# A change to a kernel

A Trainium2 kernel in Tile. Each change is traced through the code before it is run; then its result is given, and at the end why.

## The inputs

From the reference program:

~~~python
D_MODEL = 1024
BATCH = 1
SEQ = 256
DEPTH = 2
PLE_DIM = 256
BLOCK = 128
EPS = 1e-6
ROPE_THETA = 10000.0
MLA_HEADS = 8
MLA_Q_LORA = 384
MLA_KV_LORA = 256
MLA_NOPE = 64
MLA_ROPE = 32
MLA_V = 64
MLA_IN = MLA_Q_LORA + MLA_KV_LORA + MLA_ROPE
MLA_OUT = MLA_HEADS * MLA_V
DIFF_HEADS = 4
DIFF_QK = 64
DIFF_V = 2 * DIFF_QK
DIFF_QK_W = DIFF_HEADS * 2 * DIFF_QK
DIFF_IN = 2 * DIFF_QK_W + DIFF_HEADS * DIFF_V
DIFF_OUT = DIFF_HEADS * DIFF_V
SB_HEADS = 8
SB_DIM = 64
SB_W = SB_HEADS * SB_DIM
SB_IN = 3 * SB_W
SB_OUT = SB_W
D_IN = MLA_IN + DIFF_IN + SB_IN
N_BRANCH = 3
D_FF = 2816
kernel_name = "hybrid_mla_diff_stickbreak_macaron_ple"
~~~

The reference program's inputs, by name, type and shape:

~~~text
x: float32 [1, 256, 1024]
p: float32 [2, 1, 256, 256]
g_ffn1: float32 [2, 1024]
w1_a: float32 [2, 1024, 2816]
w3_a: float32 [2, 1024, 2816]
w2_a: float32 [2, 2816, 1024]
g_mix: float32 [2, 1024]
w_in: float32 [2, 1024, 3744]
g_cq: float32 [2, 384]
g_ckv: float32 [2, 256]
w_uq: float32 [2, 384, 768]
w_ukv: float32 [2, 256, 1024]
lambda_q1: float32 [2, 64]
lambda_k1: float32 [2, 64]
lambda_q2: float32 [2, 64]
lambda_k2: float32 [2, 64]
g_subln: float32 [2, 128]
w_o_mla: float32 [2, 512, 1024]
w_o_diff: float32 [2, 512, 1024]
w_o_sb: float32 [2, 512, 1024]
w_branch_gate: float32 [2, 1024, 3072]
w_out: float32 [2, 1024, 1024]
g_ffn2: float32 [2, 1024]
w1_b: float32 [2, 1024, 2816]
w3_b: float32 [2, 1024, 2816]
w2_b: float32 [2, 2816, 1024]
g_ple: float32 [2, 1024]
w_ple_gate: float32 [2, 1024, 1024]
w_ple_proj: float32 [2, 256, 1024]
g_final: float32 [1024]
~~~

## The kernel

This version passes the check below. Parts that the changes do not touch are left out, as marked.

~~~python
import math
from contextlib import ExitStack
import concourse.bass as bass
import concourse.tile as tile
from concourse import mybir
from concourse._compat import with_exitstack
F32 = mybir.dt.float32
F32R = mybir.dt.float32r
AF = mybir.ActivationFunctionType
ALU = mybir.AluOpType
PSUM = bass.MemoryType.PSUM
P = 128
L = 2
S = 256
TB = S // P
D = 1024
KT = D // P
FF = 2816
FC = 256
NFC = FF // FC
EPS = 1e-6
NEG = -1.0e30
MLA_H, DIFF_H, SB_H = 8, 4, 8
ROPE_T = 10000.0
SLOPE = [2.0 ** (-8.0 * (j + 1) / DIFF_H) for j in range(DIFF_H)]
U = 1024
@with_exitstack
def trunk(ctx: ExitStack, tc: tile.TileContext, a: dict, out: bass.AP):
    nc = tc.nc
    V, A, G, PE = nc.vector, nc.scalar, nc.gpsimd, nc.tensor
    cp = ctx.enter_context(tc.tile_pool(name="cp", bufs=1))
    wp = ctx.enter_context(tc.tile_pool(name="wp", bufs=1))
    sp = ctx.enter_context(tc.tile_pool(name="sp", bufs=6))
    ps = ctx.enter_context(tc.tile_pool(name="ps", bufs=2, space=PSUM))
    n_tile = [0]
    def nm(s):
        n_tile[0] += 1
        return f"{s}_{n_tile[0]}"
    def const(name, shape):
        t = cp.tile(shape, F32, tag=name, name=name)
        tc.keep_in_program_order(nc.sync.dma_start(t, a[name]))
        return t
    cp.tile([P, 96], F32, tag="pad", name="pad")
    xhi = cp.tile([P, TB, KT, P], F32R, tag="xhi", name="xhi")
    xlo = cp.tile([P, TB, KT, P], F32R, tag="xlo", name="xlo")
    h = [cp.tile([P, D], F32, tag=f"h{tb}", name=f"h{tb}") for tb in range(TB)]
    cp.tile([P, 32], F32, tag="pad2", name="pad2")
    A.preload_act_table_set("silu_and_others")
    gcol = cp.tile([P, L, 4, KT], F32, tag="gcol", name="gcol")
# ... lines 50 to 54 left out
    ones = cp.tile([P, P], F32, tag="ones", name="ones")
    G.memset(ones, 1.0)
    nones = cp.tile([P, P], F32R, tag="nones", name="nones")
    A.mul(nones, ones, -1.0)
    mhalf = cp.tile([P, 1], F32, tag="mhalf", name="mhalf")
    G.memset(mhalf, -0.5)
    def load(src, n=U, pool=None, step=U):
        raw = wp.tile([P, U], F32, tag="raw", name=nm("raw"), bufs=4)
        if pool is None:
            hi = wp.tile([P, U], F32R, tag="whi", name=nm("whi"), bufs=7)
            lo = wp.tile([P, U], F32R, tag="wlo", name=nm("wlo"), bufs=7)
        else:
            hi = pool.tile([P, U], F32R, tag="whi", name=nm("whi"), bufs=4)
            lo = pool.tile([P, U], F32R, tag="wlo", name=nm("wlo"), bufs=4)
        for i in range(0, n, step):
            c = slice(i, min(i + step, n))
            nc.sync.dma_start(raw[:, c], src[:, c])
            A.copy(hi[:, c], raw[:, c])
            V.tensor_tensor(out=lo[:, c], in0=raw[:, c], in1=hi[:, c].bitcast(F32), op=ALU.subtract)
        return hi, lo
    def split_w(w):
        hi = wp.tile([P, U], F32R, tag="whi", name=nm("whi"), bufs=7)
        lo = wp.tile([P, U], F32R, tag="wlo", name=nm("wlo"), bufs=7)
        split_T(w, hi, lo)
        return hi, lo
    def behind(ins, table):
        order = mybir.DependencyInfo(mybir.DependencyClass.NoSync, mybir.DependencyReason.DATA)
        tc.add_manual_dep(ins.ins, table.ins.name, order, reason="behind")
    def mm3(o, lhs, rhs, first, last, **more):
        PE.matmul(o, lhs[0], rhs[0], start=first, stop=False, **more)
        PE.matmul(o, lhs[0], rhs[1], start=False, stop=False, **more)
        PE.matmul(o, lhs[1], rhs[0], start=False, stop=last, **more)
    def bank(tag, bufs):
        return ps.tile([P, 512], F32, tag=tag, name=nm(tag), bufs=bufs)
    def bank_mm():
        return bank("mm", 2)
    def bank_tr():
        return bank("tr", 2)
    def bank_acc():
        return bank("acc", 4)
    def x_at(tb, kt):
        return xhi[:, tb, kt, :], xlo[:, tb, kt, :]
    def small(name, w=1):
        return sp.tile([P, w], F32, tag=f"sm{w}", name=nm(name), bufs=12)
    def scratch():
        return sp.tile([P, 512], F32, tag="xg", name=nm("xg"), bufs=2)
    def rsqrt_mean(ss, d):
        m = small("ms")
        G.tensor_scalar(out=m, in0=ss, scalar1=1.0 / d, scalar2=EPS, op0=ALU.mult, op1=ALU.add)
        r = sp.tile([P, 1], F32, tag="rr", name=nm("r"), bufs=24)
        G.tensor_tensor(out=r, in0=m, in1=mhalf, op=ALU.pow)
        return r
    def split_T(t, hi, lo):
        A.copy(hi, t)
        V.tensor_tensor(out=lo, in0=t, in1=hi.bitcast(F32), op=ALU.subtract)
    def split_g(src, hi, lo, g):
        A.activation(hi, src, AF.Copy, scale=g)
        V.scalar_tensor_tensor(
            out=lo, in0=src, scalar=g, in1=hi.bitcast(F32), op0=ALU.mult, op1=ALU.subtract,
        )
    def norm_T(tb, g):
        for n in range(2):
            t = bank_tr()
            for j in range(4):
                k = 4 * n + j
                PE.transpose(t[:, j * P : (j + 1) * P], h[tb][:, k * P : (k + 1) * P], ident)
            xg = scratch()
            x4 = xg.rearrange("p (j t) -> p j t", j=4)
            gb = g[:, 4 * n : 4 * n + 4, None].to_broadcast([P, 4, P])
            V.tensor_tensor(out=x4, in0=t.rearrange("p (j t) -> p j t", j=4), in1=gb, op=ALU.mult)
            split_T(x4, xhi[:, tb, 4 * n : 4 * n + 4, :], xlo[:, tb, 4 * n : 4 * n + 4, :])
    def norm_r(tb, cuts=(0, 512, D)):
        n = len(cuts) - 1
        ss = small("ss", n)
        for i in range(n):
            junk = sp.tile([P, 512], F32, tag="junk", name=nm("junk"), bufs=1)
            w = cuts[i + 1] - cuts[i]
            A.activation(junk[:, :w], h[tb][:, cuts[i] : cuts[i + 1]], AF.Square, accum_out=ss[:, i : i + 1])
        part = ss[:, 0:1]
        for i in range(1, n - 1):
            t = small("ss1")
            G.tensor_tensor(out=t, in0=part, in1=ss[:, i : i + 1], op=ALU.add)
            part = t
        t = small("ss1")
        G.tensor_scalar(out=t, in0=part, scalar1=1.0 / D, scalar2=EPS, op0=ALU.mult, op1=ALU.add)
        m = small("ms")
        G.tensor_scalar(out=m, in0=ss[:, n - 1 : n], scalar1=1.0 / D, scalar2=t, op0=ALU.mult, op1=ALU.add)
        rr = sp.tile([P, 1], F32, tag="rr", name=nm("r"), bufs=24)
        G.tensor_tensor(out=rr, in0=m, in1=mhalf, op=ALU.pow)
        return rr
    pend = []
    def settle():
        while pend:
            pend.pop()()
    def ffn(li, w13, w2, r, g, first=False, aside=None):
        nonlocal ident
        with tc.tile_pool(name=nm("fp"), bufs=3) as fp:
            def wtile():
                return fp.tile([P, U], F32, tag="wr", name=nm("wr"), bufs=12)
            def t512(name):
                return fp.tile([P, 512], F32, tag="t512", name=nm(name), bufs=5)
            if first:
                un0 = start(wtile)
            acc = []
            ffT = {}
            opened = {}
            prs = {}
            def up(c, un, bank, then=None):
                os = []
                for tb in range(TB):
                    o = bank()
                    for kt in range(KT):
                        w = [x[:, (kt % 2) * 512 : (kt % 2) * 512 + 512] for x in un[kt // 2]]
                        mm3(o, x_at(tb, kt), w, kt == 0, kt == KT - 1)
                        if kt == 1:
                            settle()
                    os.append(o)
                    if r is not None:
                        gated(c, tb, o, r[tb])
                    if tb == 0 and then is not None:
                        then()
                return os
            def up_unit(c, i, os):
                un = load(w13[li, c, i])
                if i == 0:
                    os.extend(bank_mm() for _ in range(TB))
                for tb in range(TB):
                    for kt in (2 * i, 2 * i + 1):
                        w = [x[:, (kt % 2) * 512 : (kt % 2) * 512 + 512] for x in un]
                        mm3(os[tb], x_at(tb, kt), w, kt == 0, kt == KT - 1)
                if i == 3:
                    for tb in range(TB):
                        gated(c, tb, os[tb], r[tb])
            def gated(c, tb, o, scale):
                act = fp.tile([P, FC], F32, tag="act", name=nm("act"), bufs=2)
                A.activation(act, o[:, :FC], AF.Silu, scale=scale)
                pr = fp.tile([P, FC], F32, tag="pr", name=nm("pr"), bufs=6)
                V.scalar_tensor_tensor(
                    out=pr, in0=o[:, FC:], scalar=scale, in1=act, op0=ALU.mult, op1=ALU.mult
                )
                prs[c, tb] = pr
            def turn(c):
                fhi = fp.tile([P, 2, S], F32R, tag="fhi", name=nm("fhi"), bufs=4)
                flo = fp.tile([P, 2, S], F32R, tag="flo", name=nm("flo"), bufs=4)
                ffT[c] = (fhi, flo)
                t = bank_tr()
                for tb in range(TB):
                    for j in range(2):
                        PE.transpose(
                            t[:, j * S + tb * P : j * S + (tb + 1) * P], prs[c, tb][:, j * P : (j + 1) * P], ident
                        )
                split_T(t.rearrange("p (j t) -> p j t", j=2), fhi, flo)
            def down(c, j, w, tb, n):
                kt = 2 * c + j
                f = [x[:, j, tb * P : (tb + 1) * P] for x in ffT[c]]
                mm3(acc[2 * tb + n], f, [x[:, n * 512 : (n + 1) * 512] for x in w], kt == 0, kt == 2 * NFC - 1)
            def down_unit(c, j):
                w = load(w2[li, 2 * c + j])
                for tb in range(TB):
                    for n in range(2):
                        down(c, j, w, tb, n)
            fx = {1: [x[:, 0, 0:4, :] for x in (xhi, xlo)], 2: [x[:, 0, 4:8, :] for x in (xhi, xlo)]}
            def x_forms():
                rho = small("rho")
                V.reciprocal(rho, r[0])
                V.tensor_tensor(out=rho, in0=rho, in1=r[1], op=ALU.mult)
                dg = scratch()[:, :P]
                V.tensor_scalar_mul(dg, ident, rho)
                o = bank_tr()
                PE.matmul(o[:, :P], ones, dg, start=True, stop=True)
                rb = fp.tile([P, P], F32, tag="rb", name=nm("rb"), bufs=1)
                A.copy(rb, o[:, :P])
                ts = [wtile() for _ in range(3)]
                a10, a11, a00, a01, s1 = [ts[i // 2][:, (i % 2) * 512 : (i % 2) * 512 + 512] for i in range(5)]
                yield
                def v4(t):
                    return t.rearrange("p (j t) -> p j t", j=4)
                def sub(out, a, b):
                    V.tensor_tensor(out=out, in0=a, in1=b, op=ALU.subtract)
                def quarter(t):
                    q = [fp.tile([P, 4, P], F32R, tag=f"q{i}", name=nm("q"), bufs=5) for i in range(2)]
                    split_T(v4(t), *q)
                    return q
                def whole(t, tb, n):
                    c = slice(4 * n, 4 * n + 4)
                    V.tensor_tensor(
                        out=v4(t), in0=xhi[:, tb, c, :].bitcast(F32), in1=xlo[:, tb, c, :].bitcast(F32), op=ALU.add
                    )
                    if tb:
                        V.tensor_tensor(out=v4(t), in0=v4(t), in1=rb[:, None, :].to_broadcast([P, 4, P]), op=ALU.mult)
                whole(a10, 1, 0)
                whole(a11, 1, 1)
                sub(s1, a10, a11)
                fx[5] = quarter(s1)
                yield
                whole(a00, 0, 0)
                whole(a01, 0, 1)
                sub(s1, s1, a00)
                V.tensor_tensor(out=a01, in0=a01, in1=s1, op=ALU.add)
                fx[3] = quarter(a01)
                yield
                fx[6] = quarter(s1)
                sub(a10, a00, a10)
                fx[7] = quarter(a10)
                fx[4] = quarter(a11)
                yield
            ORDER = (1, 2, 5, 3, 6, 7, 4)
            def pair(c, bank):
                t = {q: [wtile() for _ in range(2)] for q in "xywz"}
                fw = {}
                quarters = {"x": (0, 0), "y": (1, 0), "w": (0, 1), "z": (1, 1)}
                def at(q, u):
                    kh, nh = quarters[q]
                    return w13[li, c + nh, 2 * kh + u]
                def fetch(q):
                    for u in range(2):
                        nc.sync.dma_start(t[q][u], at(q, u))
                def add(q, other):
                    for u in range(2):
                        V.tensor_tensor(out=t[q][u], in0=t[q][u], in1=t[other][u], op=ALU.add)
                def plus(q, other):
                    for u in range(2):
                        nc.gpsimd.dma_start(t[q][u], at(other, u), accum_op=ALU.add)
                def form(i):
                    if i == 1:
                        add("x", "w")
                    elif i == 2:
                        add("x", "z")
                    elif i == 3:
                        plus("w", "z")
                    else:
                        add("y", "x")
                def make(i):
                    fw[i] = [split_w(w) for w in t[{1: "x", 2: "y", 5: "x", 3: "z", 6: "x", 7: "w", 4: "y"}[i]]]
                def product(o, i, start=False):
                    for kt in range(4):
                        m = [y[:, (kt % 2) * 512 : (kt % 2) * 512 + 512] for y in fw[i][kt // 2]]
                        mm3(o, [y[:, kt, :] for y in fx[i]], m, start and kt == 0, kt == 3, skip_group_check=True)
                def sum_(out, a, b, op=ALU.add):
                    V.tensor_tensor(out=out, in0=a, in1=b, op=op)
                def products():
                    o = bank()
                    product(o, 1, True)
                    m1 = t512("m1")
                    A.copy(m1, o)
                    yield
                    product(o, 2)
                    gated(c, 0, o, r[0])
                    yield
                    o = bank()
                    product(o, 5, True)
                    c5 = t512("c5")
                    A.copy(c5, o)
                    yield
                    product(o, 3)
                    v = t512("v")
                    A.copy(v, o)
                    yield
                    o = bank()
                    product(o, 6, True)
                    u2 = t512("u2")
                    sum_(u2, o, m1)
                    sum_(v, v, u2, ALU.subtract)
                    gated(c + 1, 0, v, r[0])
                    yield
                    product(o, 7)
                    sum_(m1, o, m1)
                    sum_(c5, c5, m1, ALU.subtract)
                    gated(c + 1, 1, c5, r[0])
                    yield
                    o = bank()
                    product(o, 4, True)
                    sum_(m1, o, m1)
                    gated(c, 1, m1, r[0])
                    yield
                return make, fetch, form, products()
            def block(now, plan, then=None):
                make, _, form, ps = now
                following = None
                k = 0
                for kind, *arg in plan:
                    if kind == "S":
                        if k < 6:
                            make(ORDER[k + 1])
                        if k < 4:
                            form((1, 2, 3, 4)[k])
                        if then is not None:
                            if k == 2:
                                following = pair(*then)
                                following[1]("x")
                            elif k == 3:
                                following[1]("y")
                            elif k == 4:
                                following[1]("w")
                            elif k == 5:
                                following[1]("z")
                            elif k == 6:
                                following[0](1)
                        next(ps)
                        k += 1
                    elif kind == "P":
                        up_unit(*arg, opened.setdefault(arg[0], []))
                    elif kind == "D":
                        down_unit(*arg)
                    elif kind == "F":
                        next(forms, None)
                    else:
                        turn(*arg)
                return following
            forms = x_forms()
            os0 = up(0, un0 if first else [load(w13[li, 0, i]) for i in range(4)], bank_mm)
            wg = pair(5, bank_tr)
            un = []
            for i in range(4):
                un.append(load(w13[li, 1, i]))
                if first and i < 2:
                    load_h(i)
                if not first and i > 0:
                    wg[1]("xyw"[i - 1])
            if first:
                ident = const("ident", [P, P])
                r = [norm_r(tb) for tb in range(TB)]
                for tb, o in enumerate(os0):
                    gated(0, tb, o, r[tb])
                for q in "xyw":
                    wg[1](q)
                up(1, un, bank_acc, lambda: next(forms))
            else:
                for _ in forms:
                    pass
                up(1, un, bank_mm)
            wg[1]("z")
            acc.extend(bank_acc() for _ in range(4))
            turn(0)
            wg[0](1)
            if first:
                later()
            wg = block(wg, [
                ("P", 2, 0), ("F",), ("S",), ("D", 0, 0), ("F",), ("S",), ("P", 2, 1), ("F",), ("S",),
                ("D", 0, 1), ("P", 2, 2), ("S",), ("T", 1), ("P", 2, 3), ("S",), ("P", 3, 0), ("S",),
                ("P", 3, 1), ("D", 1, 0), ("S",), ("T", 2),
            ], (7, bank_tr))
            wg = block(wg, [
                ("S",), ("P", 3, 2), ("T", 6), ("D", 1, 1), ("T", 5), ("S",), ("P", 3, 3), ("D", 2, 0), ("S",),
                ("P", 4, 0), ("D", 2, 1), ("S",), ("T", 3), ("P", 4, 1), ("D", 6, 0), ("S",), ("D", 6, 1),
                ("S",), ("D", 5, 0), ("S",),
            ], (9, bank_tr))
            if aside is not None:
                aside()
            block(wg, [
                ("S",), ("D", 5, 1), ("T", 8), ("P", 4, 2), ("T", 7), ("S",), ("D", 3, 0), ("P", 4, 3), ("S",),
                ("D", 3, 1), ("S",), ("D", 8, 0), ("S",), ("D", 8, 1), ("T", 4), ("S",), ("D", 7, 0), ("S",),
                ("D", 7, 1), ("T", 10),
            ])
            block((None, None, None, iter(())), [
                ("D", 4, 0), ("T", 9), ("D", 4, 1),
            ])
            un = {(c, j): load(w2[li, 2 * c + j]) for c in (9, 10) for j in range(2)}
            ro = []
            for tb in range(TB):
                for n in range(2):
                    for c, j in un:
                        down(c, j, un[c, j], tb, n)
                    hn = h[tb][:, n * 512 : (n + 1) * 512]
                    V.scalar_tensor_tensor(
                        out=hn, in0=acc[2 * tb + n], scalar=0.5, in1=hn, op0=ALU.mult, op1=ALU.add
                    )
                    if tb == 1 and n == 0:
                        norm_T(0, g)
                ro.append(norm_r(tb))
            pend.append(lambda: norm_T(1, g))
            return ro
    def mixer(li, r, g_next):
        with tc.tile_pool(name=nm("xp"), bufs=1) as xp, tc.tile_pool(name=nm("tp"), bufs=2) as tp:
            HALF = (slice(0, P), slice(P, 3 * P))
            TOK = (slice(0, P), slice(P, 2 * P))
            made = {}
            def make_rbc():
                rbc = xp.tile([P, S], F32, tag="rbc", name=nm("rbc"))
                o = bank_tr()
                for tb in range(TB):
                    dg = scratch()[:, :P]
                    V.tensor_scalar_mul(dg, ident, r[tb])
                    PE.matmul(o[:, TOK[tb]], ones, dg, start=True, stop=True)
                A.copy(rbc, o[:, :S])
                made["rbc"] = rbc
            def make_lam():
                dots = small("dots", 2)
                j64 = sp.tile([P, 64], F32, tag="j64", name=nm("j64"), bufs=2)
                for i in range(2):
                    V.tensor_tensor(out=j64, in0=lamv[:, li, 2 * i, :], in1=lamv[:, li, 2 * i + 1, :], op=ALU.mult)
                    V.reduce_sum(dots[:, i : i + 1], j64, axis=mybir.AxisListType.X)
                ex = small("ex", 2)
                A.activation(ex, dots, AF.Exp)
                lam = sp.tile([P, 1], F32, tag="lam", name=nm("lam"), bufs=2)
                lam_init = 0.8 - 0.6 * math.exp(-0.3 * li)
                V.scalar_tensor_tensor(
                    out=lam, in0=ex[:, 0:1], scalar=lam_init, in1=ex[:, 1:2], op0=ALU.add, op1=ALU.subtract
                )
                gs = sp.tile([P, 1], F32, tag="gs", name=nm("gs"), bufs=2)
                V.tensor_scalar_mul(gs, gsub[:, li : li + 1], 1.0 - lam_init)
                made["lam"], made["gs"] = lam, gs
            def qk_proj(base, name):
                t = made[name] = xp.tile([P, 8, S], F32, tag="w0" if base else "w2", name=nm(name))
                for i in range(8):
                    w = load(a["wqk"][li, base + i])
                    o = bank_mm()
                    for kt in range(KT):
                        wl = [x[:, kt * P : (kt + 1) * P] for x in w]
                        xr = [xhi[:, :, kt, :], xlo[:, :, kt, :]]
                        mm3(o[:, :S].rearrange("p (b t) -> p b t", b=TB), wl, xr, kt == 0, kt == KT - 1)
                    sc = 1.0 if i >= 4 else 0.125 if base else 0.125 / SLOPE[i]
                    V.scalar_tensor_tensor(
                        out=t[:, i, :], in0=o[:, :S], scalar=sc, in1=made["rbc"], op0=ALU.mult, op1=ALU.mult
                    )
                    yield 1
            def v_proj(i, name):
                v = made[name] = xp.tile([P, TB, 512], F32, tag="vA" if i else "vB", name=nm(name))
                un = [load(a["wv"][li, i, j]) for j in range(4)]
                for tb in range(TB):
                    o = bank_mm()
                    for kt in range(KT):
                        w = [x[:, (kt % 2) * 512 : (kt % 2) * 512 + 512] for x in un[kt // 2]]
                        mm3(o, x_at(tb, kt), w, kt == 0, kt == KT - 1)
                        if kt == 1:
                            settle()
                    A.mul(v[:, tb, :], o, r[tb])
                    yield 2
            def gates(b):
                if b == 2:
                    gl = xp.tile([P, 2, TB, 512], F32, tag="w1", name=nm("gate"))
                for n in range(2):
                    if b == 2:
                        gt = gl[:, n]
                    else:
                        gt = xp.tile([P, TB, 512], F32, tag="gate", name=nm("gate"), bufs=4)
                    made["gate", b, n] = gt
                    un = [load(a["wg"][li, b, n, j]) for j in range(4)]
                    for tb in range(TB):
                        o = bank_mm()
                        for kt in range(KT):
                            w = [x[:, (kt % 2) * 512 : (kt % 2) * 512 + 512] for x in un[kt // 2]]
                            mm3(o, x_at(tb, kt), w, kt == 0, kt == KT - 1)
                        A.mul(gt[:, tb, :], o, r[tb])
                        yield 2
            def squash(b):
                for n in range(2):
                    gt = made["gate", b, n]
                    behind(A.activation(gt, gt, AF.Sigmoid), made["table"])
            def proj_o(b, name):
                y = made[name]
                squash(b)
                if b == 0:
                    made["merged"] = xp.tile([P, TB, D], F32, tag="w0", name=nm("merged"))
                merged = made["merged"]
                for n in range(2):
                    c = slice(n * 512, (n + 1) * 512)
                    gt = made["gate", b, n]
                    un = [load(a["wo"][li, b, n, j]) for j in range(2)]
                    for tb in range(TB):
                        o = bank_mm()
                        for kt in range(4):
                            w = [x[:, (kt % 2) * 512 : (kt % 2) * 512 + 512] for x in un[kt // 2]]
                            mm3(o, [x[:, kt, TOK[tb]] for x in y], w, kt == 0, kt == 3)
                        mc = merged[:, tb, c]
                        if b == 0:
                            V.tensor_tensor(out=mc, in0=o, in1=gt[:, tb, :], op=ALU.mult)
                        else:
                            t = scratch()
                            V.tensor_tensor(out=t, in0=o, in1=gt[:, tb, :], op=ALU.mult)
                            V.tensor_tensor(out=mc, in0=mc, in1=t, op=ALU.add)
                        yield 1
            def turn_merged(n):
                for tb in range(TB):
                    t = bank_tr()
                    for j in range(4):
                        k = 4 * n + j
                        PE.transpose(
                            t[:, j * P : (j + 1) * P], made["merged"][:, tb, k * P : (k + 1) * P], ident,
                        )
                    split_T(
                        t.rearrange("p (j t) -> p j t", j=4),
                        xhi[:, tb, 4 * n : 4 * n + 4, :], xlo[:, tb, 4 * n : 4 * n + 4, :],
                    )
            def mla_down():
                un = [load(a["wz"][li, i], 672) for i in range(KT)]
                cq2 = tp.tile([P, 2, 384], F32, tag="t2", name=nm("cq"), bufs=1)
                made["mla"] = []
                os = [[bank_acc(), bank_acc()] for _ in range(TB)]
                for kt in range(KT):
                    for tb in range(TB):
                        for i, (b0, b1) in enumerate(((0, 384), (384, 672))):
                            w = [x[:, b0:b1] for x in un[kt]]
                            mm3(os[tb][i][:, : b1 - b0], x_at(tb, kt), w, kt == 0, kt == KT - 1)
                for tb, o in enumerate(os):
                    cq = cq2[:, tb, :]
                    A.mul(cq, o[0][:, :384], r[tb])
                    ck = tp.tile([P, 384], F32, tag="e", name=nm("ck"), bufs=4)[:, :288]
                    A.mul(ck, o[1][:, :288], r[tb])
                    junk = sp.tile([P, 512], F32, tag="junk", name=nm("junk"), bufs=1)
                    s = small("ssq", 2)
                    A.activation(junk[:, :384], cq, AF.Square, accum_out=s[:, 0:1])
                    A.activation(junk[:, :256], ck[:, :256], AF.Square, accum_out=s[:, 1:2])
                    made["mla"].append((cq, ck, rsqrt_mean(s[:, 0:1], 384), rsqrt_mean(s[:, 1:2], 256)))
            def mla_turn():
                cqT = [xp.tile([P, 4, S], F32R, tag=t, name=nm("cqT")) for t in ("yh1", "yl1")]
                ckT = [xp.tile([P, 2, S], F32R, tag=f"ckT{i}", name=nm("ckT")) for i in range(2)]
                made["cqT"], made["ckT"] = cqT, ckT
                for j in range(5):
                    t = bank_tr()
                    for tb in range(TB):
                        cq, ck = made["mla"][tb][:2]
                        src = cq[:, j * P : (j + 1) * P] if j < 3 else ck[:, (j - 3) * P : (j - 2) * P]
                        PE.transpose(t[:, TOK[tb]], src, ident)
                    hi, lo = [x[:, j % 3, :] for x in (cqT if j < 3 else ckT)]
                    split_g(t[:, :S], hi, lo, gmla[:, li, j : j + 1])
                    if j % 2:
                        yield
            def rope(dst, src, tb, nh):
                c, s = ropec[:, tb, None, :], ropes[:, tb, None, :]
                if nh > 1:
                    c, s = c.to_broadcast([P, nh, 32]), s.to_broadcast([P, nh, 32])
                t = tp.tile([P, MLA_H, 32], F32, tag="rt", name=nm("rt"), bufs=1)[:, :nh, :]
                V.tensor_tensor(out=t[:, :, 0:16], in0=src[:, :, 16:32], in1=s[:, :, 0:16], op=ALU.mult)
                V.tensor_tensor(out=t[:, :, 16:32], in0=src[:, :, 0:16], in1=s[:, :, 16:32], op=ALU.mult)
                V.tensor_tensor(out=dst, in0=src, in1=c, op=ALU.mult)
                V.tensor_tensor(out=dst, in0=dst, in1=t, op=ALU.add)
            def mla_up(tb):
                if tb == 0:
                    made["uq"] = [load(a["wuq"][li, i], 768) for i in range(3)]
                    made["ukv"] = [load(a["wukv"][li, i]) for i in range(2)]
                    for k, t in (("qT", "w0"), ("kT", "w1")):
                        made[k] = xp.tile([P, MLA_H, S], F32, tag=t, name=nm(k))[:96]
                    made["vA"] = xp.tile([P, TB, 512], F32, tag="vA", name=nm("vA"))
                _, ck, rq, rkv = made["mla"][tb]
                qf = tp.tile([P, MLA_H, 96], F32, tag="t0", name=nm("qf"), bufs=1)
# ... lines 591 to 597 left out
                kf = tp.tile([P, MLA_H, 96], F32, tag="t1", name=nm("kf"), bufs=1)
                kr = tp.tile([P, 1, 32], F32, tag="kr", name=nm("kr"), bufs=1)
# ... lines 600 to 611 left out
            def mla_heads(tb, part):
                for f, fT in (list(zip(made["qkf"], (made["qT"], made["kT"])))[part],):
                    for u in range(2):
                        t = bank_tr()
                        for j in range(4):
                            PE.transpose(t[:96, j * P : (j + 1) * P], f[:, 4 * u + j, :], ident)
                        src = t[:96, :].rearrange("p (j t) -> p j t", j=4)
                        if u == 0:
                            A.copy(fT[:, 4 * u : 4 * u + 4, TOK[tb]], src)
                        else:
                            A.copy(fT[:, 4 * u : 4 * u + 4, TOK[tb]], src)
            def scores(q, k):
                o = bank_acc()
                PE.matmul(o[:, 0:P], q[:, 0:P], k[:, 0:P], start=True, stop=True)
                PE.matmul(o[:, P : 3 * P], q[:, P : 2 * P], k, start=True, stop=True)
                return o
            def softmax_exp(o, bias, scale):
                e = tp.tile([P, 384], F32, tag="e", name=nm("e"), bufs=4)
                mx = small("mx", 2)
                for i, c in enumerate(HALF):
                    V.tensor_tensor_reduce(
                        out=e[:, c], in0=o[:, c], in1=bias[:, c], scale=1.0, scalar=-3.0e38,
                        op0=ALU.add, op1=ALU.max, accum_out=mx[:, i : i + 1],
                    )
                nmx = small("nmx", 2)
# ... lines 637 to 646 left out
            def transposed(e):
                t = bank_tr()
                for j in range(3):
                    PE.transpose(t[:, j * P : (j + 1) * P], e[:, j * P : (j + 1) * P], ident)
                eT = tp.tile([P, 384], F32, tag="eT", name=nm("eT"), bufs=3)
                made["copied"] = A.copy(eT, t[:, :384])
                return eT
            def av_T(o, rows, v, c, eT):
                vv = [v[:, tb, c] for tb in range(TB)]
                PE.matmul(o[rows, 0 : 2 * P], vv[0], eT[:, 0 : 2 * P], start=True, stop=False)
                PE.matmul(o[rows, P : 2 * P], vv[1], eT[:, 2 * P : 3 * P], start=False, stop=True)
            def mla_head(hh, y):
# ... lines 659 to 665 left out
                if hh % 2:
                    oy = bank_acc()
                    order = mybir.DependencyInfo(mybir.DependencyClass.Sync, mybir.DependencyReason.DATA)
                    for part, c in enumerate((slice(0, 2 * P), slice(2 * P, 3 * P))):
                        for i in range(2):
# ... lines 671 to 675 left out
                            if i == 0:
                                tc.add_manual_dep(ins.ins, made["copied", hh].ins.name, order, reason="side by side")
                    split_T(oy[:, :S], y[0][:, hh // 2, :], y[1][:, hh // 2, :])
            def diff_head(hh, y):
# ... lines 680 to 704 left out
                for tb in range(TB):
                    junk = sp.tile([P, 512], F32, tag="junk", name=nm("junk"), bufs=1)
# ... lines 707 to 709 left out
                yield
                t = bank_tr()
                for tb in range(TB):
                    PE.transpose(t[:, TOK[tb]], on[:, tb, :], ident)
# ... lines 714 to 719 left out
            def sb_pair(hp):
                W = 384
                qk, v = made["sqk"], made["vC"]
                x = tp.tile([P, 2, W], F32, tag="t0", name=nm("sx"), bufs=1)
# ... lines 724 to 729 left out
                for i in range(2):
                    V.tensor_tensor(out=x[:, i, :], in0=os[i][:, :W], in1=masks, op=ALU.add)
                t = tp.tile([P, 2, W], F32, tag="t1", name=nm("st"), bufs=1)
                A.activation(t, x, AF.Abs)
                A.activation(t, t, AF.Exp, scale=-1.0)
                A.activation(t, t, AF.Ln, bias=1.0)
                lb = tp.tile([P, 2, W], F32, tag="t2" if hp % 2 else "t3", name=nm("slb"), bufs=1)
                V.scalar_tensor_tensor(out=lb, in0=x, scalar=0.0, in1=t, op0=ALU.min, op1=ALU.subtract)
                V.scalar_tensor_tensor(out=x, in0=x, scalar=0.0, in1=t, op0=ALU.max, op1=ALU.add)
                xs = []
                for i in range(2):
                    xs.append([tp.tile([P, W], F32R, tag="e", name=nm("sxs"), bufs=4) for _ in range(2)])
                    split_T(x[:, i, :], *xs[i])
                yield
                for i in range(2):
                    o = bank_acc()
                    for j, xx in enumerate(xs[i]):
                        PE.matmul(o[:, :W], tri, xx, start=j == 0, stop=False)
                        PE.matmul(o[:, P : 2 * P], nones, xx[:, 2 * P : W], start=False, stop=j == 1)
                    V.tensor_tensor(out=lb[:, i, :], in0=o[:, :W], in1=lb[:, i, :], op=ALU.add)
                    tc.keep_in_program_order(A.activation(lb[:, i, :], lb[:, i, :], AF.Exp))
                if hp == SB_H // 2 - 1:
                    made["table"] = tc.keep_in_program_order(A.preload_act_table_set("sigmoid_and_others"))
                yield
                oy = bank_tr()
                for i in range(2):
                    hh = 2 * hp + i
                    av_T(oy, slice(64 * i, 64 * i + 64), v, slice(64 * hh, 64 * hh + 64), lb[:, i, :])
                if hp == 0:
                    yy = xp.tile([P, 8, S], F32R, tag="w2", name=nm("yC"))
                    made["yC"] = yy[:, 0:4, :], yy[:, 4:8, :]
                split_T(oy[:, :S], *[t[:, hp, :] for t in made["yC"]])
            def chain(*gs):
                for g in gs:
                    yield from g
            def fill(g, n):
                while n > 0:
                    k = next(g, None)
                    if k is None:
                        return
                    n -= k
            def pipeline(heads, g, n):
                live, heads = [], list(heads)
                while live or heads:
                    live = [x for x in live if next(x, 0) is None]
                    if heads:
                        live.append(heads.pop(0))
                        next(live[-1])
                    fill(g, n.pop(0) if len(n) > 1 else n[0])
            y0 = made["yA"] = [xp.tile([P, 4, S], F32R, tag=t, name=nm("yA")) for t in ("yh0", "yl0")]
# ... lines 780 to 801 left out
            y1 = made["yB"] = [xp.tile([P, 4, S], F32R, tag=t, name=nm("yB")) for t in ("yh1", "yl1")]
# ... lines 803 to 813 left out
            def half(o, un, tb, part, hook=None):
                for kt in range(4 * part, 4 * part + 4):
                    w = [x[:, (kt % 2) * 512 : (kt % 2) * 512 + 512] for x in un[kt // 2]]
                    mm3(o, x_at(tb, kt), w, kt == 0, kt == KT - 1)
                    if hook is not None and kt == 2:
                        hook()
            os = [bank_acc() for _ in range(TB)]
            for part in range(2):
                for tb in range(TB):
                    half(os[tb], wo, tb, part)
                    if part:
                        V.tensor_tensor(out=h[tb][:, 0:512], in0=os[tb], in1=h[tb][:, 0:512], op=ALU.add)
                if part == 0:
                    turn_merged(1)
            ro = []
            un = [load(a["wout"][li, 1, j]) for j in range(4)]
            for tb in range(TB):
                o = bank_acc()
                half(o, un, tb, 0, (lambda: norm_T(0, g_next)) if tb else None)
                half(o, un, tb, 1)
                V.tensor_tensor(out=h[tb][:, 512:D], in0=o, in1=h[tb][:, 512:D], op=ALU.add)
                ro.append(norm_r(tb))
            pend.append(lambda: norm_T(1, g_next))
            return ro
    def ple_in(li, pool):
        pT = [pool.tile([P, 2, S], F32R, tag=f"pT{i}", name=nm("pT")) for i in range(2)]
        praw = scratch().rearrange("p (j t) -> p j t", j=2)
        nc.sync.dma_start(praw, a["pT"][li])
        split_T(praw, *pT)
        return pT
    def ple(li, r, g_next, pT):
        last = g_next is None
        with tc.tile_pool(name=nm("pp"), bufs=1) as pp:
            tc.keep_in_program_order(A.preload_act_table_set("sigmoid_and_others"))
            pe = pp.tile([P, TB, D], F32, tag="pe", name=nm("pe"))
# ... lines 849 to 857 left out
            def part(tb, n, c0, c1, un, hook=None):
                o = bank_mm()[:, : c1 - c0]
                for kt in range(KT):
                    w = [x[:, (kt % 2) * 512 + c0 : (kt % 2) * 512 + c1] for x in un[kt // 2]]
                    mm3(o, x_at(tb, kt), w, kt == 0, kt == KT - 1)
                    if hook is not None and kt == 4:
                        hook()
                sg = pp.tile([P, 512], F32, tag="sg", name=nm("sg"), bufs=2)[:, : c1 - c0]
                A.activation(sg, o, AF.Sigmoid, scale=r[tb])
                c = slice(n * 512 + c0, n * 512 + c1)
                V.tensor_tensor(out=sg, in0=sg, in1=pe[:, tb, c], op=ALU.mult)
                V.tensor_tensor(out=h[tb][:, c], in0=h[tb][:, c], in1=sg, op=ALU.add)
            if not last:
                ro = []
                for n in range(2):
# ... lines 873 to 879 left out
            gf = pp.tile([P, D], F32, tag="gf", name="gf")
            nc.scalar.dma_start(gf, a["gf"].to_broadcast([P, D]))
            uns = [[load(a["wpg"][li, n, j], pool=pp if n else None) for j in range(4)] for n in range(2)]
            for tb in range(TB):
                part(tb, 0, 0, 512, uns[0])
                o = pp.tile([P, D], F32, tag="of", name=nm("of"), bufs=2)
                hg = pp.tile([P, 512], F32, tag="hg", name=nm("hg"))
# ... lines 887 to 898 left out
                )
                nc.sync.dma_start(out[tb * P : (tb + 1) * P, 512:D], o[:, 512:D])
    def start(wtile):
        warm = bank_tr()
        for i in range(10):
            PE.matmul(warm[:, :P], ones, ones, start=i == 0, stop=i == 9)
        un = []
        for k in range(0, KT, 2):
            hi = wp.tile([P, U], F32R, tag="whi", name=nm("whi"), bufs=7)
            lo = wp.tile([P, U], F32R, tag="wlo", name=nm("wlo"), bufs=7)
            for j in range(2):
                t = wtile()[:, : S + 512]
                nc.sync.dma_start(t, a["xw"][:, k + j, :])
                src = t[:, :S].rearrange("p (b t) -> p b t", b=TB)
                xh, xl = xhi[:, :, k + j, :], xlo[:, :, k + j, :]
# ... lines 914 to 925 left out
    def load_h(tb):
        tc.keep_in_program_order(nc.sync.dma_start(h[tb], a["x"][tb * P : (tb + 1) * P, :]))
    def later():
        nonlocal gmla, gsub, ropec, ropes, lamv, maskm, biasd, masks, tri
        gmla, gsub, ropec, ropes, lamv, maskm, biasd, masks, t = [const(*x) for x in late]
        tri = cp.tile([P, P], F32R, tag="trir", name="trir")
        A.copy(tri, t)
    ident = gmla = gsub = ropec = ropes = lamv = maskm = biasd = masks = tri = None
    r = None
    for li in range(L):
        g = [gcol[:, li, j, :] for j in range(4)]
        r = ffn(li, a["w13a"], a["w2a"], r, g[1], first=li == 0)
        r = mixer(li, r, g[2])
        with tc.tile_pool(name=nm("pi"), bufs=1) as pi:
# ... lines 940 to 942 left out
def _layout(i):
# ... lines 944 to 949 left out
    def tiles(w, kk, ncol):
        l, k, n = w.shape
        w = w.reshape(l, k // (P * kk), kk, P, n // ncol, ncol)
        return c(w.transpose(0, 4, 1, 3, 2, 5).reshape(l, n // ncol, k // (P * kk), P, kk * ncol))
# ... lines 954 to 970 left out
    o["wo"] = tiles(wo, 2, 512).reshape(L, 3, 2, 2, P, U)
    o["wg"] = tiles(f["w_branch_gate"], 2, 512).reshape(L, 3, 2, 4, P, U)
    o["wout"] = tiles(f["w_out"], 2, 512)
    o["wpg"] = tiles(f["w_ple_gate"], 2, 512)
# ... lines 975 to 1001 left out
def kernel(**inputs):
# ... lines 1003 to 1007 left out
    for name, v in _layout(inputs).items():
        arrays[f"in_{name}"] = v
        aps[name] = nc.dram_tensor(f"in_{name}", list(v.shape), mybir.dt.from_np(v.dtype), kind="ExternalInput").ap()
    out = nc.dram_tensor("out_0", [S, D], F32, kind="ExternalOutput").ap()
# ... lines 1012 to 1016 left out
~~~

## The check

Each version is built for the chip and then run in the instruction-level simulator with its race detector on. The run must end, and the outputs must be finite and agree with the reference within bounds. A version can fail by a data race, a semaphore race, a deadlock, NaN or inf, wrong values, a read of memory that it has not written, or a refusal by the build. The simulator fills memory that was never written with NaN and refuses most reads of bytes that still belong to an earlier tile. Tile gives a tile its slot at its first write; tiles of one tag take their slots in the order in which the code first writes them, while other ready work may be reordered; a deadlock over slots is found when the kernel is built.

## Change 1, to the kernel above

~~~diff
--- before.py
+++ after.py
@@ -266,9 +266,12 @@
                 def at(q, u):
                     kh, nh = quarters[q]
                     return w13[li, c + nh, 2 * kh + u]
+                fetched = set()
                 def fetch(q):
                     for u in range(2):
-                        nc.sync.dma_start(t[q][u], at(q, u))
+                        if q not in fetched:
+                            nc.sync.dma_start(t[q][u], at(q, u))
+                    fetched.add(q)
                 def add(q, other):
                     for u in range(2):
                         V.tensor_tensor(out=t[q][u], in0=t[q][u], in1=t[other][u], op=ALU.add)
@@ -328,16 +331,18 @@
                     gated(c, 1, m1, r[0])
                     yield
                 return make, fetch, form, products()
-            def block(now, plan, then=None):
-                make, _, form, ps = now
+            def block(now, plan, then=None, lead=0):
+                make, fetch, form, ps = now
                 following = None
                 k = 0
                 for kind, *arg in plan:
                     if kind == "S":
+                        if k == lead:
+                            form(1)
                         if k < 6:
                             make(ORDER[k + 1])
-                        if k < 4:
-                            form((1, 2, 3, 4)[k])
+                        if 0 < k < 4:
+                            form(k + 1)
                         if then is not None:
                             if k == 2:
                                 following = pair(*then)
@@ -358,6 +363,8 @@
                         down_unit(*arg)
                     elif kind == "F":
                         next(forms, None)
+                    elif kind == "Q":
+                        fetch(*arg)
                     else:
                         turn(*arg)
                 return following
@@ -376,24 +383,23 @@
                 r = [norm_r(tb) for tb in range(TB)]
                 for tb, o in enumerate(os0):
                     gated(0, tb, o, r[tb])
-                for q in "xyw":
-                    wg[1](q)
+                wg[1]("x")
                 up(1, un, bank_acc, lambda: next(forms))
             else:
                 for _ in forms:
                     pass
                 up(1, un, bank_mm)
-            wg[1]("z")
+                wg[1]("z")
             acc.extend(bank_acc() for _ in range(4))
             turn(0)
             wg[0](1)
+            wg = block(wg, [
+                ("P", 2, 0), ("Q", "y"), ("F",), ("S",), ("D", 0, 0), ("Q", "w"), ("F",), ("P", 2, 1),
+                ("Q", "z"), ("S",), ("F",), ("S",), ("D", 0, 1), ("P", 2, 2), ("S",), ("T", 1), ("P", 2, 3),
+                ("S",), ("P", 3, 0), ("S",), ("P", 3, 1), ("D", 1, 0), ("S",), ("T", 2),
+            ], (7, bank_tr), int(first))
             if first:
                 later()
-            wg = block(wg, [
-                ("P", 2, 0), ("F",), ("S",), ("D", 0, 0), ("F",), ("S",), ("P", 2, 1), ("F",), ("S",),
-                ("D", 0, 1), ("P", 2, 2), ("S",), ("T", 1), ("P", 2, 3), ("S",), ("P", 3, 0), ("S",),
-                ("P", 3, 1), ("D", 1, 0), ("S",), ("T", 2),
-            ], (7, bank_tr))
             wg = block(wg, [
                 ("S",), ("P", 3, 2), ("T", 6), ("D", 1, 1), ("T", 5), ("S",), ("P", 3, 3), ("D", 2, 0), ("S",),
                 ("P", 4, 0), ("D", 2, 1), ("S",), ("T", 3), ("P", 4, 1), ("D", 6, 0), ("S",), ("D", 6, 1),
~~~

### Trace

1. The hunks, in the diff's order.
- `fetch` gets a Python set `fetched`. It touches `t[q][u]`, tag "wr", 12 slots.
- `block` gets `lead=0` and unpacks `fetch`. `form(1)` moves to the head of trip `k == lead`; forms 2 to 4 come from `0 < k < 4`.
- Kind "Q" calls `fetch(*arg)`.
- When `first`, only "x" is fetched before `up(1, ...)`. The fetch of "z" moves into the `else`.
- The first plan gets three Q items, and its second S now follows `("P", 2, 1)`. `later()` moves behind this block. No tile, shape, tag or bank count is new.

2. Is every quarter fetched exactly once? In `fetch("y")`, u runs 0 and 1 while "y" is absent from the set, so two DMAs go out; `fetched.add(q)` stands after the loop. With `first` true: x before `up`, then y, w, z by Q. With `first` false: x, y, w in the `for i in range(4)` loop (i = 1, 2, 3) and z in the `else`; the three Q items then issue nothing. Without the guard a Q there would reload the same raw bytes before any form has changed them. Pairs 7 and 9 call `following[1]` once per quarter at k = 2, 3, 4, 5. The last call passes `(None, None, None, iter(()))`, four values for four names, and its plan has neither S nor Q. No name is undefined.

3. Are tiles read before they are written when `first` is true (lead = 1)?
- `wg[0](1)` splits x, which is fetched.
- S, k=0: `k == lead` is false; `make(2)` splits y, fetched by `("Q", "y")` just earlier; product 1 uses `fw[1]`.
- S, k=1: `form(1)` does x += w, and `("Q", "w")` stands before it. `make(5)` splits x = x+w. `form(2)` does x += z; `("Q", "z")` stands directly before this S.
- S, k=2: `make(3)` splits raw z; `form(3)` accumulates z's DRAM bytes into w.
- S, k=3: `make(6)` splits x; `form(4)` does y += x.
- k=4 makes 7 from w, k=5 makes 4 from y, and k=6 makes nothing for this pair.
Every read has its writer ahead of it.

4. Do the values match the old order? The old order at k=0 was `make(2)`, `form(1)`; at k=1, `make(5)`, `form(2)`. The inputs are disjoint: `make(2)` reads y, `form(1)` writes x and reads w. With lead 0, `form(1)` merely precedes `make(2)` in trip 0. With lead 1 it lands before `make(5)`, its first consumer. x is still raw when `make(1)` reads it, in both cases. For k = 1, 2, 3, `form(k + 1)` gives 2, 3, 4, equal to the old tuple. The values are the same.

5. Can the accumulating DMA into w meet another access? `plus("w", "z")` runs at k=2 through `nc.gpsimd.dma_start(..., accum_op=ALU.add)`. Earlier accesses of w are the sync-queue fetch and the read in `form(1)`, now one trip before it with lead 1. The Trainium skill's DMA page says an accumulate must wait for the earlier DMA's semaphore and that a shared queue is not a substitute. All three name the same tile `t["w"][u]`, so Tile's dependency tracking emits waits for the write and the read. The accumulate and cast rule (GpSimd issues it) is met as well, F32 to F32.

6. Are the F steps still ahead of their products? `next(forms)` in `up` runs to the first yield. F1 precedes S0 and makes `fx[5]`; F2 follows `("Q", "w")` and makes `fx[3]`; F3 precedes the third S and makes `fx[6]`, `fx[7]`, `fx[4]`. Product 5 runs at k=2, product 3 at k=3, product 6 at k=4, 7 at k=5, 4 at k=6. Tags q0 and q1 take five tiles each against bufs=5.

7. Do the 12 "wr" slots hold in the new first-write order? `start` shows one `wtile()` per j, so 8 tiles (their readers are left out, but they lie earlier and are unchanged). Then x(2), y(2), ts[0] and ts[2] in F1, w(2), ts[1] in F2, z(2): 11 tiles. The 11 fit once start's tiles free 7 slots, and none of those releases depends on this block. At k=2 the next pair's x needs 2: one spare slot, and the three ts tiles end in F3, written before that S. So far 13 tiles, 1 release needed, 3 available. k=3, y: 15 tiles, 3 needed; ts gives 3, and old z gives 2 after `make(3)`. k=4, w: 17 tiles, 5 needed and 5 given. Old x also ends at k=3 with `form(4)`, giving 7. k=5, z: 19 tiles, 7 needed; w adds 2 after `make(7)`. Each release precedes the write that needs it, so no cycle forms, even behind a sync queue in program order.

8. Do whi and wlo, bufs=7, survive `("P", 2, 1)` moving ahead of the second S? Live after `make(1)`: 2; P 2,0 adds a transient 1; `make(2)` makes 4, and product 1 returns it to 2. D 0,0 and P 2,1 add at most 2 transient tiles, so 4; `make(5)` gives 6, and product 2 then frees 2. In this block the PE work that frees a tile is always written before the load needing its slot.

9. PSUM: product 1 opens a "tr" bank at k=0 and product 2 continues it at k=1 with `start` false. Between them run D 0,0 (acc banks) and P 2,0 and 2,1 (the two "mm" banks opened at i=0). The PSUM page of the Trainium skill says a `first_mm` clears bits over its own 2 KiB bank, and these are other banks, so product 1's bits stay. F2 uses no PSUM; T 1 opens a "tr" bank only after k=3. Chunk 2's units still run i = 0, 1, 2, 3.

10. Does anything read the late constants before `later()`? In the first block `turn` uses `ident`, fetched by `const("ident", ...)`; `x_forms` uses `ident`, `ones` and `rb`. `gmla`, `ropec`, `masks` and `tri` are read in `mixer`, after `ffn` returns. `later()` still runs once, before the second block, with the same `cp` tags, so space does not grow.

11. Weighing: no fault was met. The riskiest new access is `add("x", "w")` with w fetched inside the block; `if k == lead: form(1)` with `int(first)` as lead puts it after `("Q", "w")` and before `make(5)`. The next risk is the changed slot order of "wr", closed by the count in step 7. The forecast is a pass, with a small remainder for scheduling around the moved DMAs.

Verdict before the run: it passes the check (chance of passing: 92 in 100).

### Result

The version passed the check. It also gave the right result on a Trainium2 chip.

## Why change 1 passed

A near version read memory that it had not written, or went out of bounds:

~~~text
RuntimeError: Attempt to read data for sbuf tensor wr_27_208 (id: 36) accessed memory that's potentially conflicting with
  - wr_14_132 (line 153, id: 25)
~~~

From that version to this one:

~~~diff
--- before.py
+++ after.py
@@ -395,7 +395,7 @@
             wg[0](1)
             wg = block(wg, [
-                ("P", 2, 0), ("Q", "y"), ("F",), ("S",), ("D", 0, 0), ("Q", "w"), ("F",), ("S",), ("P", 2, 1),
-                ("Q", "z"), ("F",), ("S",), ("D", 0, 1), ("P", 2, 2), ("S",), ("T", 1), ("P", 2, 3), ("S",),
-                ("P", 3, 0), ("S",), ("P", 3, 1), ("D", 1, 0), ("S",), ("T", 2),
+                ("P", 2, 0), ("Q", "y"), ("F",), ("S",), ("D", 0, 0), ("Q", "w"), ("F",), ("P", 2, 1),
+                ("Q", "z"), ("S",), ("F",), ("S",), ("D", 0, 1), ("P", 2, 2), ("S",), ("T", 1), ("P", 2, 3),
+                ("S",), ("P", 3, 0), ("S",), ("P", 3, 1), ("D", 1, 0), ("S",), ("T", 2),
             ], (7, bank_tr), int(first))
             if first:
~~~

The easiest place to break it is the late fetch of quarter "z" when `first` is true. With `int(first)` as `lead`, the trip k=1 runs `form(1)` (x += w), `make(5)`, then `form(k + 1)`, which is `form(2)`: `add("x", "z")`. So z must be fetched before the second `("S",)`, and the passing plan has `("Q", "z"), ("S",)` there. w is covered by `("Q", "w")` before the same S, y by `("Q", "y")` before the first.

The near version put the second S ahead of `("P", 2, 1), ("Q", "z")`. Its `add("x", "z")` then read two "wr" tiles that no DMA had written yet. Tile gives a slot at the first write, so such a read can land on bytes of another "wr" tile. The message says just that: a read for `wr_27_208` met memory of `wr_14_132`. That `wr_27_208` is a z tile is likely, since the message names no quarter; the differing lines change no other fetch against its reader. The deciding rule, write before read, comes from the check's statement and the message; the trip order comes from the code. The old plan was safe because `wg[1]("z")` stood before the block.

The trace in hindsight. The forecast was right. Step 3 decided it: "`("Q", "z")` stands directly before this S", with `form(2)` in trip k=1. Step 9 is false where it says "Between them run D 0,0 (acc banks) and P 2,0 and 2,1": `("P", 2, 0)` stands before the first S, so between product 1 and product 2 only D 0,0 and P 2,1 issue matmuls. Its conclusion stands. Step 11 ranked `add("x", "w")` as riskiest; the near run shows z to be the tight one, which step 3 had closed. The slot recount of step 7 holds: 8 + 11 - 12 = 7, then 13, 15, 17 and 19 tiles. It leans on left-out lines of `start`; the pass settles that doubt.

To carry over. When prefetches move from before a scheduled block into its plan, list for each trip every tile its make and form steps read, and check that the fetch of each stands before that trip's entry.
